# A change to a kernel

A Trainium2 kernel in raw Bass. Each change is traced through the code before it is run; then its result is given, and at the end why.

## The inputs

From the reference program:

~~~python
D_MODEL = 1024
BATCH = 1
SEQ = 256
DEPTH = 2
CHUNK = 64
N_META = 16
N_MIXERS = 2
EPS = 1e-6
GLA_HEADS = 4
GLA_KEY = D_MODEL // 2
GLA_DK = GLA_KEY // GLA_HEADS
GLA_DV = D_MODEL // GLA_HEADS
GLA_GATE_RANK = 16
GLA_TAU = 16.0
GLA_IN = 2 * GLA_KEY + 2 * D_MODEL
ATT_HEADS = 8
ATT_HEAD_DIM = D_MODEL // ATT_HEADS
KV_LATENT = 256
IDX_HEADS = 8
IDX_DIM = 64
TOPK_MAX = 256
Q_BLOCK = 128
DSA_IN = ATT_HEADS * ATT_HEAD_DIM + KV_LATENT + IDX_HEADS * IDX_DIM + IDX_DIM + IDX_HEADS
REL_BUCKETS = 32
REL_MAX_DIST = 128
D_FF = -(-(8 * D_MODEL) // (3 * 256)) * 256
N_GLA = (DEPTH + 1) // 2
N_DSA = DEPTH // 2
N_A = DEPTH // 2
N_B = DEPTH - N_A
LEFT_CHUNKS = 8
BAND = (LEFT_CHUNKS + 1) * CHUNK
PAD = LEFT_CHUNKS * CHUNK
D_RNN = D_MODEL
LRU_BLOCKS = 8
LRU_BW = D_RNN // LRU_BLOCKS
CONV_W = 4
LRU_C = 8.0
N_HEADS = 16
HEAD_DIM = D_MODEL // N_HEADS
MAX_REL = 2 * CHUNK
MIN_REL = -(CHUNK - 1)
NREL = MAX_REL - MIN_REL + 1
D_FF_2 = 4 * D_MODEL
def setup_inputs(seed=0):
    out = dict(first_inputs(seed))
    for name, value in second_inputs(seed + 1).items():
        if name != "x":
            out[name + "_2"] = value
    return out
def setup_inputs(seed=0):
    import zlib
    import numpy as np
    out = dict(_drawn_inputs(seed))
    spreads = {}
    factors = {'dsa_g_kv': 3.384,
     'a_b_gate_2': 8.0,
     'kv_norm_2': 4.582,
     'k_norm_2': 8.0,
     'b_norm_2': 8.0,
     'b_q_norm_2': 8.0,
     'b_rel_bias_2': 7.367}
    for name, (base, spread) in spreads.items():
        noise = np.random.default_rng([zlib.crc32(name.encode()), seed]).standard_normal(out[name].shape)
        drawn = base * np.exp(spread * noise) if base else spread * noise
        out[name] = __import__('jax').numpy.asarray(drawn.astype(out[name].dtype))
    for name, factor in factors.items():
        out[name] = (out[name] * factor).astype(out[name].dtype)
    return out
~~~

## The kernel

This version passes the check below. Parts that the changes do not touch are left out, as marked.

~~~python
from contextlib import ExitStack
import concourse.bass as bass
import numpy as np
from concourse import mybir
F32 = mybir.dt.float32
F32R = mybir.dt.float32r
BF16 = mybir.dt.bfloat16
ALU = mybir.AluOpType
ACT = mybir.ActivationFunctionType
AX = mybir.AxisListType
P = 128
D = 1024
KD = D // P
META = 16
SEQ = 256
# ... lines 16 to 18 left out
GLA_HEADS, GLA_DK, GLA_DV, RANK = 4, 128, 256, 16
# ... lines 20 to 24 left out
IDX_HEADS, IDX_DIM, TOPK = 8, 64, 64
FF2T = 4 * D // P
HEADS2, HD2 = 16, 64
NREL2 = 192
LRU_C = 8.0
# ... lines 30 to 35 stand in the diff
MASKED = -1.0e30
TILES = 8
RING = 4
WARM_UP = 14
AHEAD = 3
PHASES = [("k", 4), ("a1", 1), ("v", 8), ("q", 4), ("r", 8), ("gla_out", 8),
          ("ffn0_in", 2 * FFT), ("ffn0_out", 3 * KD),
# ... lines 43 to 49 stand in the diff
for _name, _n in PHASES:
    FIRST[_name] = UNITS
    UNITS += _n
# ... lines 53 to 59 stand in the diff
    MT[_name] = _m
    _m += _n
COLS = {}
_c = 0
for _name, _n in [("norm_mix0", 8), ("norm_mix1", 8), ("norm_ffn0", 8), ("norm_ffn1", 8), ("norm_final", 8),
                  ("b_a", 4), ("g_out", 8), ("g_kv", 2), ("a_norm", 8), ("conv_w", 32), ("conv_b", 8),
                  ("b_gate", 16), ("lam", 8), ("kv_norm", 8), ("b_norm", 8), ("k_norm", 1), ("q_norm", 1),
# ... lines 67 to 70 left out
C_ID, C_GSEL, C_HSEL, C_PAIR, C_GBRD = 0, 128, 160, 288, 290
C_HBRD = C_GBRD + 512
NCONST = C_HBRD + 1024
# ... lines 74 to 78 left out
        for half in range(2):
            c[64 * half:64 * half + 64, C_HSEL + 16 * m + 2 * m + half] = 1.0
            c[2 * m + half, C_HBRD + P * m + 64 * half:C_HBRD + P * m + 64 * half + 64] = 1.0
    for half in range(2):
# ... lines 83 to 98 left out
    at = (P - 1) - np.arange(P)[:, None] + np.arange(T)[None, :]
    bias1 = rel_bias[bucket_line()[at]].transpose(0, 2, 1)
    at = np.clip(np.arange(SEQ)[None, :] - np.arange(P)[:, None], 0, NREL2 - 1)
# ... lines 102 to 104 left out
def build(nc, hT, weights, cols, w_a2, bias1_rows, bias2_rows, constants, outT):
    ctx = ExitStack()
    with ctx:
# ... lines 108 to 112 left out
        w_hi = sb("w_hi", [P, RING, TILES * P], F32R)
        w_lo = sb("w_lo", [P, RING, TILES * P], F32R)
        h = sb("h", [P, KD, T])
        x_hi = sb("x_hi", [P, KD, T], F32R)
        x_lo = sb("x_lo", [P, KD, T], F32R)
# ... lines 118 to 120 left out
        rstd = sb("rstd", [P, T])
# ... lines 122 to 125 left out
        con = sb("con", [P, NCONST])
        ones = sb("ones", [P, P])
        eps = sb("eps", [P, 2])
# ... lines 129 to 132 left out
        ident = con[:, C_ID:C_ID + P]
        def region():
            stack = ExitStack()
            def get(name, shape, dt=F32):
                return stack.enter_context(nc.sbuf_tensor(name, shape, dt))
            return stack, get
        stack, get = region()
# ... lines 140 to 152 left out
        S = get("S", [P, 2, GLA_HEADS, GLA_DV])
# ... lines 154 to 161 left out
        stack, get = region()
# ... lines 163 to 170 left out
        stack, get = region()
# ... lines 172 to 198 left out
        stack, get = region()
# ... lines 200 to 213 left out
        stack, get = region()
        y_s = get("y_s", [P, 2, SEQ])
        y2_s = get("y2_s", [P, 2, SEQ])
        m_hi = get("m_hi", [P, FF2T, SEQ], F32R)
        m_lo = get("m_lo", [P, FF2T, SEQ], F32R)
        stack.close()
        stack, get = region()
# ... lines 221 to 234 stand in the diff
        lg2 = get("lg2", [P, 2, 2, SEQ])
        pe2 = get("pe2", [P, 2, 2, SEQ])
        pn2 = get("pn2", [P, 2, 2, SEQ])
        pt2 = get("pt2", [P, 2, 2 * SEQ])
        nmx2 = get("nmx2", [P, 2 * HEADS2])
        rs2 = get("rs2", [P, 2 * HEADS2])
        ri2 = get("ri2", [P, 2 * HEADS2])
        o2_hi, o2_lo = xq_hi, xq_lo
        stack.close()
        def bank(name):
            return ctx.enter_context(nc.psum_tensor(name, [P, 512], F32))
        acc = [bank(f"acc{b}") for b in range(4)]
        stat = bank("stat")
        pa = [bank("pa0"), bank("pa1")]
# ... lines 249 to 256 stand in the diff
        hi_ready = sem("hi_ready")
        lo_ready = sem("lo_ready")
        units_used = sem("units_used")
        acc_free = sem("acc_free")
# ... lines 261 to 266 left out
        x_ready = sem("x_ready")
# ... lines 268 to 272 left out
        def s_(name):
            if name not in sems:
                sems[name] = sem(name)
            return sems[name]
        own = [0]
        def own_wait(dve, ins):
            own[0] += 1
            ins.then_inc(dve_own, 1)
            dve.wait_ge(dve_own, own[0])
        def col(name, n=0):
            return par[:, COLS[name] + n:COLS[name] + n + 1]
        def dcol(name, n):
            return par[:, bass.ds(n + COLS[name], 1)]
        def tile_read(phase, n=0):
            return n + (MT[phase] + 1)
        NORMS = ["mix0", "ffn0", "mix1", "ffn1", "final", "mlp0", "att2", "mlp1"]
        NORM = {n: k for k, n in enumerate(NORMS)}
        XN = {"mix0": 0, "ffn0": 1, "mix1": 2, "ffn1": 3, "lru": 4, "mlp0": 5, "att2": 6, "mlp1": 7}
        block = ctx.enter_context(nc.Block())
        @block.sync
        def _(sp):
# ... lines 294 to 312 left out
                sp.wait_ge(acc_free, tile_read("mlp1_out", 2 * quarter + 1))
# ... lines 314 to 316 left out
        def _(pool):
# ... lines 318 to 347 left out
            pool.wait_ge(units_used, FIRST["dsa_c"])
            pool.dma_start(bias1[:, :, :], bias1_rows)\
                .then_inc(s_("bias1_loaded"), 16)
            for t in range(2 * ATT_HEADS):
                hd, qt = t // 2, t % 2
# ... lines 353 to 361 left out
            for norm in ("ffn1", "final"):
                add_squares(norm, xt)
            for half in range(2):
                q = slice(4 * half, 4 * half + 4)
                pool.wait_ge(s_("gate_read"), 4 * half + 4)
                pool.wait_ge(s_("conv_ready"), KD)
                pool.tensor_tensor(b_s[:, q, :], gsig[:, q, SEQ:2 * SEQ], xc[:, q, :], ALU.mult).then_inc(s_("ix"), 1)
            for n in range(KD):
                pool.wait_ge(s_("scanned"), n + 1)
                pool.wait_ge(s_("gelu_ready"), 1 if n < 4 else 2 if n < 7 else 3)
# ... lines 372 to 380 stand in the diff
                if k >= 2:
                    pool.wait_ge(s_("ptr2"), k - 1)
                scale = ri2[:, 2 * k:2 * k + 2].rearrange("p (g a) -> p g a", a=1).to_broadcast([P, 2, n])
                pool.tensor_tensor(pn2[:, k % 2, :, 0:n], pe2[:, k % 2, :, 0:n], scale, ALU.mult)\
# ... lines 385 to 387 left out
        def _(act):
            def split_hi(u, slot, turns):
                act.wait_ge(raw_loaded[slot], 16 * (turns + 1))
                if not (isinstance(u, int) and u < RING):
                    act.wait_ge(units_used, u - RING + 1)
                nc.scalar.copy(w_hi[:, slot, :], w_raw[:, slot, :]).then_inc(hi_ready, 1)
            def ahead(phase, k, stride=0, i=0):
                b = FIRST[phase] + k + AHEAD
                if stride == 0:
                    if b < UNITS:
                        split_hi(b, b % RING, b // RING)
                else:
                    split_hi(b + stride * i, b % RING, b // RING + (stride // RING) * i)
            def make_x(gain, n, tok, dyn=False, hi=x_hi):
                c = dcol(gain, n) if dyn else col(gain, n)
                nn = bass.ds(n, 1) if dyn else slice(n, n + 1)
                nc.scalar.activation(hi[:, nn, tok], h[:, nn, tok], ACT.Copy, scale=c).then_inc(xhi_ready, 1)
            def square(n, tok, dyn=False):
                nn = bass.ds(n, 1) if dyn else slice(n, n + 1)
                nc.scalar.activation(sq[:, nn, tok], h[:, nn, tok], ACT.Square).then_inc(sq_ready, 1)
            def root(norm, tok):
                act.wait_ge(stat_ready, NORM[norm] + 1)
                nc.scalar.activation(std[:, tok], stat[:, 0:tok.stop - tok.start], ACT.Sqrt, bias=eps[:, 0:1], scale=1.0 / D)\
                    .then_inc(std_ready, 1)
            def residual(phase, kunits, gain, tok):
                with act.Fori(0, 2) as i:
                    for j in range(4):
                        for k in range(kunits):
                            ahead(phase, kunits * j + k, 4 * kunits, i)
                        n = 4 * i + j
                        act.wait_ge(acc_free, tile_read(phase, n))
                        square(n, tok, True)
                        if gain:
                            make_x(gain, n, tok, True)
                        if gain == "final_a":
                            nc.scalar.activation(sqg[:, bass.ds(n, 1), tok], h[:, bass.ds(n, 1), tok], ACT.Square,
                                                 scale=dcol("norm_final", n)).then_inc(s_("sqg_ready"), 1)
# ... lines 425 to 477 left out
            nc.scalar.activation(o_std[:, :], stat[0:GLA_HEADS, 0:T], ACT.Sqrt, bias=eps[0:GLA_HEADS, 0:1],
                                 scale=1.0 / GLA_DV).then_inc(s_("ostd_ready"), 1)
# ... lines 480 to 554 left out
            for t in range(2 * ATT_HEADS + 4):
# ... lines 556 to 572 left out
                if t >= 4 and t % 2 == 0:
                    hd = t // 2 - 2
# ... lines 575 to 587 left out
            for n in range(KD):
# ... lines 589 to 591 left out
                nc.scalar.activation(cv[:, n % 2, 0, :], rec[:, n, 0:SEQ], ACT.Identity, scale=col("conv_w", n),
                                     bias=col("conv_b", n)).then_inc(s_("tap0_ready"), 1)
# ... lines 594 to 619 left out
            def gelu(first, stop):
                act.wait_ge(acc_free, tile_read("lru_mix", stop - 1))
# ... lines 622 to 638 left out
            for n in range(KD):
                act.wait_ge(s_("lru_mid"), n + 1)
                nc.scalar.copy(lr_hi[:, n, :], b_s[:, n, :]).then_inc(s_("lr_hi_ready"), 1)
# ... lines 642 to 644 left out
            def relu_mlp(layer, norm):
# ... lines 646 to 651 left out
                def step(i, j):
# ... lines 653 to 655 left out
                    else:
                        root(norm, xt)
                    act.wait_ge(acc_free, tile_read(ph, 4 * i + j))
                    nc.scalar.activation(y2_s[:, j % 2, :], y_s[:, j % 2, :], ACT.Square).then_inc(s_("y2_ready"), 1)
                for j in range(4):
                    step(0, j)
                with act.Fori(1, FF2T // 4) as i:
                    for j in range(4):
                        step(i, j)
# ... lines 665 to 698 stand in the diff
                    if t >= 2:
                        act.wait_ge(s_("norm2"), t - 1)
                    for g in range(2):
                        ins = nc.scalar.activation(pe2[:, t % 2, g, 0:n], lg2[:, t % 2, g, 0:n], ACT.Exp,
                                                   bias=nmx2[:, 2 * t + g:2 * t + g + 1],
                                                   accum_out=rs2[:, 2 * t + g:2 * t + g + 1])
                    ins.then_inc(s_("exp2"), 1)
# ... lines 706 to 712 stand in the diff
                ahead("mlp1_out", k)
        @block.tensor
        def _(pe):
            def unit(u, slot, out, xh, xl, tok, first, last, ntiles=TILES, k0=0, gate=None):
                pe.wait_ge(lo_ready, u + 1)
                for n in range(ntiles):
                    if gate is not None:
                        pe.wait_ge(gate[0], gate[1] + k0 + n + 1)
                    wh = w_hi[:, slot, n * P:(n + 1) * P]
                    wl = w_lo[:, slot, n * P:(n + 1) * P]
                    k = k0 + n
                    nc.tensor.matmul(out, wh, xh[:, k, tok], start=first and n == 0, stop=False)
                    nc.tensor.matmul(out, wh, xl[:, k, tok], start=False, stop=False)
                    ins = nc.tensor.matmul(out, wl, xh[:, k, tok], start=False, stop=last and n == ntiles - 1)
                return ins.then_inc(units_used, 1)
            def four(phase, k, mt, stride, i, xh, xl, tok, gate=None, kunits=1, ktail=TILES, norm=None, norm_at=0):
                n = tok.stop - tok.start
                for j in range(4):
                    m = mt + j + (4 * i if stride else 0)
                    if not (isinstance(m, int) and m < 4):
                        pe.wait_ge(acc_free, m - 3)
                    for c in range(kunits):
                        b = FIRST[phase] + k + kunits * j + c
                        u = b + stride * i if stride else b
                        unit(u, b % RING, acc[j][:, 0:n], xh, xl, tok, c == 0, c == kunits - 1,
                             ktail if c == kunits - 1 else TILES, TILES * c, gate if j == 0 else None)
                    if norm and j == norm_at:
                        sum_squares(*norm)
            def sum_squares(norm, tok):
                if norm == "final":
                    pe.wait_ge(s_("sqg_added"), KD - 1)
                    nc.tensor.matmul(pa[0][:, 0:SEQ], ones[:, :], sqg_sum[:, tok], start=True, stop=True)\
                        .then_inc(s_("sumg_ready"), 1)
                pe.wait_ge(sq_added, (KD - 1) * (NORM[norm] + 1))
                nc.tensor.matmul(stat[:, 0:tok.stop - tok.start], ones[:, :], sqsum[:, tok], start=True, stop=True)\
                    .then_inc(stat_ready, 1)
            def residual(phase, xh, xl, tok, kunits, ktail, gate):
                with pe.Fori(0, 2) as i:
                    four(phase, 0, MT[phase], 4 * kunits, i, xh, xl, tok, gate, kunits, ktail)
            allt, xt = slice(0, T), slice(META, T)
            st = slice(0, SEQ)
            pe.wait_ge(setup, 3)
            def keep_warm(out, count):
                for _ in range(count):
                    nc.tensor.matmul(out[:, 0:P], ones[:, :], ones[:, :], start=True, stop=True)
# ... lines 758 to 892 left out
            for k in range(2):
                u = FIRST["uv"] + k
                pe.wait_ge(lo_ready, u + 1)
                for b in range(3):
                    g = 3 * k + b
                    keys = slice(b * P, min((b + 1) * P, T))
                    out = acc[g % 4][0:keys.stop - keys.start, :]
                    pe.wait_ge(acc_free, MT["uv"] + g - 3)
                    for c in range(2):
                        wh = w_hi[:, u % RING, 4 * c * P:4 * (c + 1) * P]
                        wl = w_lo[:, u % RING, 4 * c * P:4 * (c + 1) * P]
# ... lines 904 to 909 left out
            def scores1(t):
                hd, qt = t // 2, t % 2
# ... lines 912 to 932 left out
            def values1(t):
                hd, qt = t // 2, t % 2
# ... lines 935 to 944 left out
            for t in range(2 * ATT_HEADS + 2):
# ... lines 946 to 949 left out
                if t == 2:
                    pe.wait_ge(acc_free, MT["dsa_out"])
# ... lines 952 to 958 left out
            for e, item in enumerate(LRU_MIX):
                u, k = FIRST["lru_mix"] + e, int(item[1])
                if item[0] == "y":
                    pe.wait_ge(acc_free, MT["lru_mix"] + k - 3)
                    unit(u, u % RING, acc[k % 4][:, 0:SEQ], x_hi, x_lo, xt, True, True)
                    continue
                pe.wait_ge(lo_ready, u + 1)
                if k == 0:
                    pe.wait_ge(s_("std_lru"), 1)
                for j in range(4):
# ... lines 969 to 972 left out
                    for half in range(2):
                        out = gate_bank[j][:, half * SEQ:(half + 1) * SEQ]
                        t0 = (2 * j + half) * P
                        wh = w_hi[:, u % RING, t0:t0 + P]
                        wl = w_lo[:, u % RING, t0:t0 + P]
                        nc.tensor.matmul(out, wh, xc_hi[:, n, :], start=True, stop=False)
                        nc.tensor.matmul(out, wh, xc_lo[:, n, :], start=False, stop=False)
                        ins = nc.tensor.matmul(out, wl, xc_hi[:, n, :], start=False, stop=True)
                    if j < 3:
                        ins.then_inc(s_("gate_psum"), 1)
                ins.then_inc(units_used, 1)
            residual("lru_out", lr_hi, lr_lo, st, 1, TILES, (s_("lr_ready"), 0))
            def relu_mlp(layer, norm):
                ph = f"mlp{layer}_in"
                four(ph, 0, MT[ph], 4, 0, x_hi, x_lo, xt, (x_ready, 8 * XN[norm]), norm=(norm, xt))
                with pe.Fori(1, FF2T // 4) as i:
# ... lines 989 to 1050 stand in the diff
                                     k2[HD2 * g:HD2 * (g + 1), m, 0:n], start=True, stop=True).then_inc(s_("qk2"), 1)
# ... lines 1052 to 1090 stand in the diff
            V = nc.vector
            def split_lo(u, slot):
                dve.wait_ge(hi_ready, u + 1)
                V.tensor_tensor(w_lo[:, slot, :], w_raw[:, slot, :], w_hi[:, slot, :].bitcast(F32), ALU.subtract)\
                    .then_inc(lo_ready, 1)
            def ahead(phase, k, stride=0, i=0):
                b = FIRST[phase] + k + AHEAD
                if stride == 0:
                    if b < UNITS:
                        split_lo(b, b % RING)
                else:
                    split_lo(b + stride * i, b % RING)
            def unit_done(phase, k, stride=0, i=0):
                b = FIRST[phase] + k + 1
                dve.wait_ge(units_used, b + stride * i if stride else b)
            def scaled(out, bank_ap, tok):
                return V.tensor_tensor(out, bank_ap, rstd[:, tok], ALU.mult).then_inc(acc_free, 1)
            def make_x_lo(gain, n, tok, nth, dyn=False, lo=x_lo, hi=x_hi):
# ... lines 1109 to 1111 left out
                V.scalar_tensor_tensor(out=lo[:, nn, tok], in0=h[:, nn, tok], scalar=c,
                                       in1=hi[:, nn, tok].bitcast(F32), op0=ALU.mult, op1=ALU.subtract)\
                    .then_inc(x_ready, 1)
            def inverse(norm, tok):
                dve.wait_ge(std_ready, NORM[norm] + 1)
                V.reciprocal(rstd[:, tok], std[:, tok]).then_inc(rstd_ready, 1)
                dve.wait_ge(rstd_ready, NORM[norm] + 1)
            def residual(phase, kunits, gain, norm, tok):
                n_tok = tok.stop - tok.start
                with dve.Fori(0, 2) as i:
                    for j in range(4):
                        for k in range(kunits - 1):
                            ahead(phase, kunits * j + k, 4 * kunits, i)
                        n = 4 * i + j
                        nn = bass.ds(n, 1)
                        unit_done(phase, kunits * j + kunits - 1, 4 * kunits, i)
                        V.tensor_tensor(h[:, nn, tok], h[:, nn, tok],
                                        acc[j][:, 0:n_tok].rearrange("p (a t) -> p a t", a=1), ALU.add)\
                            .then_inc(acc_free, 1)
                        ahead(phase, kunits * j + kunits - 1, 4 * kunits, i)
                        if gain:
                            make_x_lo(gain, n, tok, XN[norm], True)
# ... lines 1134 to 1162 left out
            for k in range(8):
# ... lines 1164 to 1182 left out
                elif k == 7:
                    for c, (lo, hi) in enumerate(CHUNKS):
                        last = V.tensor_tensor(zabs[:, :, lo:hi], cum[:, :, hi - 1:hi].to_broadcast([P, 4, hi - lo]),
# ... lines 1186 to 1508 left out
            def relu_mlp(layer, norm):
                base = FF2T * layer
                ph = f"mlp{layer}_in"
                def trail(n, j):
                    dve.wait_ge(s_("m_hi_ready"), n + (base + 1))
                    V.tensor_tensor(m_lo[:, bass.ds(n, 1), :], y2_s[:, j % 2:j % 2 + 1, :],
                                    m_hi[:, bass.ds(n, 1), :].bitcast(F32), ALU.subtract).then_inc(s_("m_ready"), 1)
                def turn(i):
                    for j in range(4):
                        unit_done(ph, j, 4, i)
                        V.scalar_tensor_tensor(out=y_s[:, j % 2, :], in0=acc[j][:, 0:SEQ], scalar=0.0, in1=rstd[:, xt],
                                               op0=ALU.max, op1=ALU.mult).then_inc(acc_free, 1)
# ... lines 1521 to 1525 left out
                inverse(norm, xt)
                turn(0)
                with dve.Fori(1, FF2T // 4) as i:
                    turn(i)
# ... lines 1530 to 1575 stand in the diff
                    off = SEQ - n
                    dve.wait_ge(s_("qk2"), 2 * t + 2)
                    if t >= 2:
                        dve.wait_ge(s_("exp2"), t - 1)
                    for g in range(2):
                        hd = 2 * m + g
                        ins = V.scalar_tensor_tensor(out=lg2[:, qt, g, 0:n], in0=score2_bank[qt][g][:, 0:n],
# ... lines 1583 to 1589 stand in the diff
                if t < HEADS2:
                    dve.wait_ge(s_("logits2"), t + 1)
                    V.tensor_reduce(nmx2[:, 2 * t:2 * t + 2], lg2[:, qt, :, 0:n], AX.X, ALU.max, negate=True)\
# ... lines 1593 to 1600 stand in the diff
                for k in range(4):
                    ahead("mlp1_out", 4 * n + k)
                unit_done("mlp1_out", 4 * n + 3)
                last = V.tensor_tensor(h[:, n, xt], h[:, n, xt], acc[n % 4][:, 0:SEQ], ALU.add).then_inc(acc_free, 1)
def pack(w):
    k, m = w.shape
    return w.reshape(k // P, P, m // P, P).transpose(2, 0, 1, 3)
def units(tiles):
    n = tiles.shape[0] // TILES
    return tiles.reshape(n, TILES, P, P).transpose(0, 2, 1, 3).reshape(n, P, TILES * P)
def weight_stream(inp):
    out = np.zeros((UNITS, P, TILES * P), np.float32)
    def put(phase, tiles):
        flat = tiles.reshape(-1, P, P)
        u = units(flat)
        out[FIRST[phase]:FIRST[phase] + len(u)] = u
# ... lines 1617 to 1629 left out
        both = np.stack([w[:FFT], w[FFT:]], axis=1)
# ... lines 1631 to 1640 left out
    put("dsa_q", pack(d[:, 0:s1]))
    put("uk", inp["dsa_w_uk"][0].reshape(2 * ATT_HEADS, P, P))
    put("uv", inp["dsa_w_uv"][0].reshape(2, 4, 2, P, P).transpose(0, 2, 1, 3, 4))
    put("dsa_out", pack(inp["dsa_w_out"][0]))
    w = pack(inp["a_w_in_2"][0])
    put("lru_rec", w[KD:])
    gates = inp["a_w_gate_2"][0].reshape(8, P, 2, P).transpose(0, 2, 1, 3).reshape(2, TILES, P, P)
    put("lru_mix", np.stack([w[int(t[1])] if t[0] == "y" else gates[int(t[1])] for t in LRU_MIX]))
    put("lru_out", pack(inp["a_w_out_2"][0]))
# ... lines 1650 to 1656 stand in the diff
def parameter_columns(inp):
    c = np.zeros((P, NCOLS), np.float32)
    def put(name, v):
        v = np.asarray(v).reshape(-1, P).T
        c[:, COLS[name]:COLS[name] + v.shape[1]] = v
# ... lines 1662 to 1682 left out
    inp = {k: np.asarray(v) for k, v in inputs.items()}
# ... lines 1684 to 1709 left out
~~~

## The check

Each version is built for the chip and then run in the instruction-level simulator with its race detector on. The run must end, and the outputs must be finite and agree with the reference within bounds. A version can fail by a data race, a semaphore race, a deadlock, NaN or inf, wrong values, a read of memory that it has not written, or a refusal by the build. The simulator fills memory that was never written with NaN and refuses most reads of bytes that still belong to an earlier tile.

## Change 1, to the kernel above

~~~diff
--- before.py
+++ after.py
@@ -30,6 +30,7 @@
 CHUNKS = [(0, META)] + [(META + CHUNK * c, META + CHUNK * (c + 1)) for c in range(SEQ // CHUNK)]
 TOKEN_TILES = [(0, META), (META, META + P), (META + P, T)]
 CHUNK_TILE = [(0, 0), (1, 0), (1, CHUNK), (2, 0), (2, CHUNK)]
+STEPS_AFTER_VALUES = [0, 1, 2, 2, 2, 2, 2, 2]
 LINE1 = 400
 NEG_INADMISSIBLE = -1.0e38
 NEG_TAKEN = -3.0e38
@@ -43,7 +44,7 @@
           ("dsa_c", 4), ("dsa_qidx", 4), ("dsa_q", 8), ("uk", 2), ("uv", 2), ("dsa_out", 8),
           ("ffn1_in", 2 * FFT), ("ffn1_out", 3 * KD),
           ("lru_rec", 8), ("lru_mix", 10), ("lru_out", 8), ("mlp0_in", FF2T), ("mlp0_out", 4 * KD),
-          ("kv2", 16), ("q2", 8), ("o2", 8), ("mlp1_in", FF2T), ("mlp1_out", 4 * KD)]
+          ("k2", 8), ("q2", 8), ("v2", 8), ("o2", 8), ("mlp1_in", FF2T), ("mlp1_out", 4 * KD)]
 LRU_MIX = ["g0", "y0", "y1", "g1", "y2", "y3", "y4", "y5", "y6", "y7"]
 LAST_OWN = len(LRU_MIX) - AHEAD
 FIRST, UNITS = {}, 0
@@ -53,7 +54,7 @@
 MT_OF = [("k", 4), ("v", 8), ("q", 4), ("r", 8), ("gla_out", 8), ("ffn0_in", 44), ("ffn0_out", 8),
          ("dsa_c", 4), ("dsa_qidx", 4), ("dsa_q", 8), ("uk", 8), ("uv", 6), ("dsa_out", 8),
          ("ffn1_in", 44), ("ffn1_out", 8), ("lru_rec", 8), ("lru_mix", 8), ("lru_out", 8),
-         ("mlp0_in", 32), ("mlp0_out", 8), ("kv2", 16), ("q2", 8), ("o2", 8), ("mlp1_in", 32),
+         ("mlp0_in", 32), ("mlp0_out", 8), ("k2", 8), ("q2", 8), ("o2", 8), ("mlp1_in", 32),
          ("mlp1_out", 8)]
 MT, _m = {}, 0
 for _name, _n in MT_OF:
@@ -221,14 +222,19 @@
         xq_hi = get("xq_hi", [P, KD, SEQ], F32R)
         xq_lo = get("xq_lo", [P, KD, SEQ], F32R)
         k2 = get("k2", [P, KD, SEQ])
-        k2sq = get("k2sq", [P, KD, SEQ])
-        v2_T = get("v2_T", [P, KD, SEQ])
         v2 = get("v2", [P, 2, D])
         q2 = get("q2", [P, KD, SEQ])
-        q2sq = get("q2sq", [P, KD, SEQ])
+        sq2 = get("sq2", [P, 4, SEQ])
+        sq2_hi = get("sq2_hi", [P, 4, SEQ], F32R)
+        sq2_lo = get("sq2_lo", [P, 4, SEQ], F32R)
+        hsel = get("hsel", [P, P], F32R)
+        hbrd = get("hbrd", [HEADS2, D], F32R)
+        rstd_tok = get("rstd_tok", [P, 2])
         k2std = get("k2std", [HEADS2, SEQ])
         k2rs = get("k2rs", [HEADS2, SEQ])
-        q2std = get("q2std", [P, 2 * HEADS2])
+        k2rs_hi = get("k2rs_hi", [HEADS2, SEQ], F32R)
+        k2rs_lo = get("k2rs_lo", [HEADS2, SEQ], F32R)
+        q2std = get("q2std", [HEADS2, SEQ])
         q2rs = get("q2rs", [P, 2 * HEADS2])
         gkq = get("gkq", [P, 1])
         bias2 = get("bias2", [P, HEADS2, SEQ])
@@ -249,8 +255,7 @@
         pt = bank("pt")
         spread_bank = [pa[0], pt, acc[2], acc[3]]
         gate_bank = [pa[0], pa[1], pt, stat]
-        score2_bank = [[pa[0], pa[1]], [pt, stat]]
-        trans2 = [acc[2], acc[3]]
+        score2_bank = [[pa[0], pa[1]], [stat, acc[1]]]
         trans1 = [pt, stat]
         state_bank = [[acc[2], acc[3]], [pa[0], pa[1]], [pt, stat], [pa[0], pa[1]], [pt, stat]]
         raw_loaded = [sem(f"raw_loaded{s}") for s in range(RING)]
@@ -372,9 +377,13 @@
                 pool.tensor_tensor(b_s[:, n, :], t_s[:, n, :], gelu_s[:, n, :], ALU.mult).then_inc(s_("lru_mid"), 1)
             for norm in ("mlp0", "att2"):
                 add_squares(norm, xt)
-            pool.wait_ge(units_used, FIRST["kv2"])
+            pool.wait_ge(units_used, FIRST["k2"])
             pool.dma_start(bias2[:, :, :], bias2_rows)\
                 .then_inc(s_("bias2_loaded"), 16)
+            for i in range(2 * KD):
+                pool.wait_ge(s_("sq2_hi_ready"), i + 1)
+                pool.tensor_tensor(sq2_lo[:, i % 4, :], sq2[:, i % 4, :], sq2_hi[:, i % 4, :].bitcast(F32),
+                                   ALU.subtract).then_inc(s_("sq2_lo_ready"), 1)
             for k in range(HEADS2):
                 n = SEQ if k % 2 else P
                 pool.wait_ge(s_("ri2_ready"), k + 1)
@@ -665,34 +674,43 @@
                 lead(FF2T - 1, 3)
             relu_mlp(0, "mlp0")
             residual("mlp0_out", 4, "kv_norm", xt)
-            for m in range(16):
-                ahead("kv2", m)
+            def square2(i, src):
+                if i >= 4:
+                    act.wait_ge(s_("sq2_added"), i - 3)
+                nc.scalar.activation(sq2[:, i % 4, :], src, ACT.Square).then_inc(s_("sq2_ready"), 1)
+                act.wait_ge(s_("sq2_ready"), i + 1)
+                nc.scalar.copy(sq2_hi[:, i % 4, :], sq2[:, i % 4, :]).then_inc(s_("sq2_hi_ready"), 1)
+            for m in range(KD):
+                ahead("k2", m)
                 if m == 0:
                     root("att2", xt)
-                if m < KD:
-                    nc.scalar.activation(xq_hi[:, m, :], h[:, m, xt], ACT.Copy, scale=col("b_norm", m))\
-                        .then_inc(s_("xq_hi_ready"), 1)
-                    act.wait_ge(acc_free, tile_read("kv2", m))
-                    nc.scalar.activation(k2sq[:, m, :], k2[:, m, :], ACT.Square).then_inc(s_("k2sq_ready"), 1)
-                elif m == 13:
+                nc.scalar.activation(xq_hi[:, m, :], h[:, m, xt], ACT.Copy, scale=col("b_norm", m))\
+                    .then_inc(s_("xq_hi_ready"), 1)
+                act.wait_ge(acc_free, tile_read("k2", m))
+                square2(m, k2[:, m, :])
+                if m == 0:
+                    nc.scalar.copy(hsel[:, :], con[:, C_HSEL:C_HSEL + P]).then_inc(s_("hsel_ready"), 1)
+                if m == 5:
+                    nc.scalar.copy(hbrd[:, :], con[0:HEADS2, C_HBRD:C_HBRD + D]).then_inc(s_("hbrd_ready"), 1)
+            for m in range(KD):
+                ahead("q2", m)
+                act.wait_ge(acc_free, tile_read("q2", m))
+                square2(KD + m, q2[:, m, :])
+                if m == 0:
                     act.wait_ge(s_("k2ss_ready"), 1)
                     nc.scalar.activation(k2std[:, :], stat[0:HEADS2, 0:SEQ], ACT.Sqrt, bias=eps[0:HEADS2, 0:1],
                                          scale=1.0 / HD2).then_inc(s_("k2std_ready"), 1)
-            for m in range(KD):
-                ahead("q2", m)
-                act.wait_ge(acc_free, tile_read("q2", m))
-                nc.scalar.activation(q2sq[:, m, :], q2[:, m, :], ACT.Square).then_inc(s_("q2sq_ready"), 1)
-            act.wait_ge(s_("q2ss_ready"), 1)
-            nc.scalar.activation(q2std[:, :], stat[:, 0:2 * HEADS2], ACT.Sqrt, bias=eps[:, 1:2])\
-                .then_inc(s_("q2std_ready"), 1)
-            for t in range(HEADS2 + 5):
+                if m == 1:
+                    act.wait_ge(s_("k2rs_ready"), 1)
+                    nc.scalar.copy(k2rs_hi[:, :], k2rs[:, :]).then_inc(s_("k2rs_hi_ready"), 1)
+            def attention_step(t):
                 if 3 <= t < HEADS2 + 3:
                     k = t - 3
                     act.wait_ge(s_("ptr2"), k + 1)
                     if k >= 2:
                         act.wait_ge(s_("pv2"), k - 1)
                     c = 2 * SEQ if k % 2 else 2 * P
-                    nc.scalar.copy(pt2[:, k % 2, 0:c], trans2[k % 2][:, 0:c]).then_inc(s_("pt2_ready"), 1)
+                    nc.scalar.copy(pt2[:, k % 2, 0:c], pt[:, 0:c]).then_inc(s_("pt2_ready"), 1)
                 if t < HEADS2:
                     n = SEQ if t % 2 else P
                     act.wait_ge(s_("max2"), t + 1)
@@ -706,7 +724,26 @@
                 if t >= 5 and t % 2:
                     m = (t - 5) // 2
                     act.wait_ge(s_("pv2"), 2 * m + 2)
-                    nc.scalar.copy(o2_hi[:, m, :], acc[m % 2][:, 0:SEQ]).then_inc(s_("o2_hi_ready"), 1)
+                    nc.scalar.copy(o2_hi[:, m, :], acc[2 + m % 2][:, 0:SEQ]).then_inc(s_("o2_hi_ready"), 1)
+            t = 0
+            for k in range(KD):
+                ahead("v2", k)
+                if k == 0:
+                    act.wait_ge(s_("q2ss_ready"), 1)
+                    nc.scalar.activation(q2std[:, :], pt[0:HEADS2, 0:SEQ], ACT.Sqrt, bias=eps[0:HEADS2, 1:2])\
+                        .then_inc(s_("q2std_ready"), 1)
+                if k % 2:
+                    dims = slice(k // 2 * SEQ, (k // 2 + 1) * SEQ)
+                    act.wait_ge(units_used, FIRST["v2"] + k + 1)
+                    act.wait_ge(s_("rstd_turned"), 1)
+                    for b in range(2):
+                        nc.scalar.activation(v2[:, b, dims], acc[0][:, b * SEQ:(b + 1) * SEQ], ACT.Copy,
+                                             scale=rstd_tok[:, b:b + 1]).then_inc(s_("v2_copied"), 1)
+                for _ in range(STEPS_AFTER_VALUES[k]):
+                    attention_step(t)
+                    t += 1
+            for t in range(t, HEADS2 + 5):
+                attention_step(t)
             residual("o2", 1, "mlp_norm1", xt)
             relu_mlp(1, "mlp1")
             for k in range(4 * KD):
@@ -989,62 +1026,86 @@
                     four(ph, 0, MT[ph], 4, i, x_hi, x_lo, xt)
                 residual(f"mlp{layer}_out", m_hi, m_lo, st, 4, TILES, (s_("m_ready"), FF2T * layer))
             relu_mlp(0, "mlp0")
-            four("kv2", 0, MT["kv2"], 4, 0, x_hi, x_lo, xt, (x_ready, 8 * XN["att2"]), norm=("att2", xt))
-            with pe.Fori(1, 3) as i:
-                four("kv2", 0, MT["kv2"], 4, i, x_hi, x_lo, xt)
-            pe.wait_ge(s_("k2sq_ready"), 8)
+            def head_squares(i, out):
+                m = i % KD
+                sel = hsel[:, 16 * m:16 * m + 16]
+                if i == 0:
+                    pe.wait_ge(s_("hsel_ready"), 1)
+                pe.wait_ge(s_("sq2_lo_ready"), i + 1)
+                nc.tensor.matmul(out[0:HEADS2, 0:SEQ], sel, sq2_hi[:, i % 4, :], start=(m == 0), stop=False)
+                ins = nc.tensor.matmul(out[0:HEADS2, 0:SEQ], sel, sq2_lo[:, i % 4, :], start=False, stop=(m == KD - 1))
+                ins.then_inc(s_("sq2_added"), 1)
+            def spread_key_scale(m):
+                if m >= 2:
+                    pe.wait_ge(s_("k2n_ready"), m - 1)
+                sel = hbrd[:, P * m:P * (m + 1)]
+                if m == 0:
+                    pe.wait_ge(s_("hbrd_ready"), 1)
+                nc.tensor.matmul(pa[m % 2][:, 0:SEQ], sel, k2rs_hi[:, :], start=True, stop=False)
+                nc.tensor.matmul(pa[m % 2][:, 0:SEQ], sel, k2rs_lo[:, :], start=False, stop=True)\
+                    .then_inc(s_("k2rs_spread"), 1)
             for m in range(KD):
-                ins = nc.tensor.matmul(stat[0:HEADS2, 0:SEQ], con[:, C_HSEL + 16 * m:C_HSEL + 16 * m + 16],
-                                       k2sq[:, m, :], start=(m == 0), stop=(m == KD - 1))
-            ins.then_inc(s_("k2ss_ready"), 1)
-            four("kv2", 12, MT["kv2"] + 12, 0, 0, x_hi, x_lo, xt)
-            def query_squares(m):
-                pe.wait_ge(s_("q2sq_ready"), m + 1)
-                for qt in range(2):
-                    ins = nc.tensor.matmul(stat[:, qt * HEADS2 + 2 * m:qt * HEADS2 + 2 * m + 2],
-                                           q2sq[:, m, qt * P:(qt + 1) * P], con[:, C_PAIR:C_PAIR + 2],
-                                           start=True, stop=True)
-                if m == KD - 1:
-                    ins.then_inc(s_("q2ss_ready"), 1)
-            def values_to_tokens(g):
-                b, half = g // 2, g % 2
-                if g:
-                    pe.wait_ge(s_("v2_copied"), g)
-                else:
-                    pe.wait_ge(acc_free, MT["q2"])
-                for k in range(4):
-                    ins = nc.tensor.transpose(pt[:, k * P:(k + 1) * P], v2_T[:, 4 * half + k, b * P:(b + 1) * P],
-                                              ident)
-                ins.then_inc(s_("v2_psum"), 1)
-            pe.wait_ge(s_("k2std_ready"), 1)
+                u = FIRST["k2"] + m
+                pe.wait_ge(acc_free, MT["k2"] + m - 3)
+                unit(u, u % RING, acc[m % 4][:, 0:SEQ], x_hi, x_lo, xt, True, True,
+                     gate=(x_ready, 8 * XN["att2"]) if m == 0 else None)
+                if m == 0:
+                    sum_squares("att2", xt)
+                if m >= 3:
+                    head_squares(m - 3, stat)
+                if m == 5:
+                    for b in range(2):
+                        ins = nc.tensor.transpose(pt[:, b * P:(b + 1) * P], rstd[:, META + b * P:META + (b + 1) * P],
+                                                  ident)
+                    ins.then_inc(s_("rstd_psum"), 1)
             for m in range(KD):
                 u = FIRST["q2"] + m
                 pe.wait_ge(acc_free, MT["q2"] + m - 3)
                 unit(u, u % RING, acc[m % 4][:, 0:SEQ], xq_hi, xq_lo, st, True, True,
                      gate=(s_("xq_ready"), 0) if m == 0 else None)
-                pe.wait_ge(s_("k2rs_ready"), 1)
+                if m == 0:
+                    for i in (5, 6, 7):
+                        head_squares(i, stat)
+                    pe.wait_ge(s_("sq2_added"), KD)
+                    pe.nop().then_inc(s_("k2ss_ready"), 1)
+                if m == 2:
+                    pe.wait_ge(s_("rstd_turned"), 1)
                 if m >= 2:
-                    pe.wait_ge(s_("k2n_ready"), m - 1)
-                nc.tensor.matmul(pa[m % 2][:, 0:SEQ], con[0:HEADS2, C_HBRD + P * m:C_HBRD + P * (m + 1)], k2rs[:, :],
-                                 start=True, stop=True).then_inc(s_("k2rs_spread"), 1)
-                if m:
-                    query_squares(m - 1)
-                if m in (2, 4):
-                    values_to_tokens(m // 2 - 1)
-            query_squares(KD - 1)
-            for g in (2, 3):
-                values_to_tokens(g)
-            pe.wait_ge(acc_free, MT["o2"])
+                    head_squares(KD + m - 2, pt)
+                if m == 3:
+                    pe.wait_ge(s_("k2rs_lo_ready"), 1)
+                if 3 <= m < 7:
+                    spread_key_scale(2 * m - 6)
+                    spread_key_scale(2 * m - 5)
+            def value_unit(k):
+                u = FIRST["v2"] + k
+                pe.wait_ge(lo_ready, u + 1)
+                if k == 0:
+                    pe.wait_ge(acc_free, tile_read("q2", 4))
+                elif k % 2 == 0:
+                    pe.wait_ge(s_("v2_copied"), k)
+                for c in range(4):
+                    n = 4 * (k % 2) + c
+                    wh = w_hi[:, u % RING, 2 * c * P:2 * (c + 1) * P]
+                    wl = w_lo[:, u % RING, 2 * c * P:2 * (c + 1) * P]
+                    for b in range(2):
+                        keys = slice(META + b * P, META + (b + 1) * P)
+                        out = acc[0][:, b * SEQ:(b + 1) * SEQ]
+                        nc.tensor.matmul(out, x_hi[:, n, keys], wh, start=(n == 0 and b == 0), stop=False)
+                        nc.tensor.matmul(out, x_lo[:, n, keys], wh, start=False, stop=False)
+                        ins = nc.tensor.matmul(out, x_hi[:, n, keys], wl, start=False,
+                                               stop=(n == KD - 1 and b == 1))
+                ins.then_inc(units_used, 1)
             def scores2(t):
                 m, qt = t // 2, t % 2
                 n = SEQ if qt else P
                 if t == 0:
                     pe.wait_ge(s_("k2n_ready"), KD)
+                    pe.wait_ge(acc_free, tile_read("q2", KD - 1))
                 if t >= 2:
                     pe.wait_ge(s_("logits2"), t - 1)
                 elif t == 1:
-                    pe.wait_ge(s_("v2_copied"), 4)
-                    pe.wait_ge(s_("q2std_ready"), 1)
+                    pe.wait_ge(s_("q2rs_ready"), 1)
                 for g in range(2):
                     nc.tensor.matmul(score2_bank[qt][g][:, 0:n],
                                      q2[HD2 * g:HD2 * (g + 1), m, qt * P:(qt + 1) * P],
@@ -1052,39 +1113,72 @@
             def transpose2(t):
                 blocks = 2 if t % 2 else 1
                 pe.wait_ge(s_("norm2"), t + 1)
-                if t >= 2:
-                    pe.wait_ge(s_("pt2_ready"), t - 1)
+                if t:
+                    pe.wait_ge(s_("pt2_ready"), t)
                 for g in range(2):
                     for b in range(blocks):
                         c = (g * blocks + b) * P
-                        ins = nc.tensor.transpose(trans2[t % 2][:, c:c + P], pn2[:, t % 2, g, b * P:(b + 1) * P], ident)
+                        ins = nc.tensor.transpose(pt[:, c:c + P], pn2[:, t % 2, g, b * P:(b + 1) * P], ident)
                 ins.then_inc(s_("ptr2"), 1)
             def values2(t):
                 m, qt = t // 2, t % 2
                 blocks = qt + 1
                 pe.wait_ge(s_("pt2_ready"), t + 1)
+                pe.wait_ge(s_("v2_copied"), m // 2 * 2 + 2)
                 if m >= 2 and qt == 0:
                     pe.wait_ge(s_("o2_ready"), m - 1)
                 for g in range(2):
                     hd = 2 * m + g
                     for b in range(blocks):
                         c = (g * blocks + b) * P
-                        ins = nc.tensor.matmul(acc[m % 2][HD2 * g:HD2 * (g + 1), qt * P:(qt + 1) * P],
+                        ins = nc.tensor.matmul(acc[2 + m % 2][HD2 * g:HD2 * (g + 1), qt * P:(qt + 1) * P],
                                                v2[:, b, hd * HD2:(hd + 1) * HD2], pt2[:, qt, c:c + P],
                                                start=(b == 0), stop=(b == blocks - 1))
                 ins.then_inc(s_("pv2"), 1)
-            scores2(0)
-            for t in range(HEADS2 + 3):
-                if t + 1 < HEADS2:
-                    scores2(t + 1)
-                if t < 3:
-                    keep_warm(acc[0], 4)
-                if 2 <= t < HEADS2 + 2:
-                    transpose2(t - 2)
-                if t >= 3:
-                    values2(t - 3)
-            pe.wait_ge(s_("o2_ready"), 8)
-            residual("o2", o2_hi, o2_lo, st, 1, TILES, None)
+            def attention_step(t):
+                if t < HEADS2:
+                    scores2(t)
+                if 3 <= t < HEADS2 + 3:
+                    transpose2(t - 3)
+                if t >= 4:
+                    values2(t - 4)
+            t = 0
+            for k in range(KD):
+                value_unit(k)
+                if k == 0:
+                    head_squares(2 * KD - 2, pt)
+                    head_squares(2 * KD - 1, pt)
+                    pe.wait_ge(s_("sq2_added"), 2 * KD)
+                    pe.nop().then_inc(s_("q2ss_ready"), 1)
+                if k == 1:
+                    pe.wait_ge(s_("q2std_ready"), 1)
+                    for b in range(2):
+                        ins = nc.tensor.transpose(stat[:, b * HEADS2:(b + 1) * HEADS2],
+                                                  q2std[:, b * P:(b + 1) * P], con[0:HEADS2, C_ID:C_ID + HEADS2])
+                    ins.then_inc(s_("q2std_turned"), 1)
+                for _ in range(STEPS_AFTER_VALUES[k]):
+                    attention_step(t)
+                    t += 1
+            for t in range(t, HEADS2 + 4):
+                attention_step(t)
+            pe.wait_ge(s_("logits2"), HEADS2)
+            for n in range(KD):
+                pe.wait_ge(s_("o2_ready"), n + 1)
+                for j in range(2):
+                    u = FIRST["o2"] + j
+                    if n == 0:
+                        pe.wait_ge(lo_ready, u + 1)
+                    wh = w_hi[:, u % RING, n * P:(n + 1) * P]
+                    wl = w_lo[:, u % RING, n * P:(n + 1) * P]
+                    nc.tensor.matmul(acc[j][:, 0:SEQ], wh, o2_hi[:, n, :], start=(n == 0), stop=False)
+                    nc.tensor.matmul(acc[j][:, 0:SEQ], wh, o2_lo[:, n, :], start=False, stop=False)
+                    ins = nc.tensor.matmul(acc[j][:, 0:SEQ], wl, o2_hi[:, n, :], start=False, stop=(n == KD - 1))
+                    if n == KD - 1:
+                        ins.then_inc(units_used, 1)
+            for j in (2, 3):
+                u = FIRST["o2"] + j
+                unit(u, u % RING, acc[j][:, 0:SEQ], o2_hi, o2_lo, st, True, True)
+            four("o2", 4, MT["o2"] + 4, 0, 0, o2_hi, o2_lo, st)
             relu_mlp(1, "mlp1")
         @block.vector
         def _(dve):
@@ -1530,46 +1624,46 @@
                 trail(FF2T - 1, 3)
             relu_mlp(0, "mlp0")
             residual("mlp0_out", 4, "kv_norm", "att2", xt)
-            ahead("kv2", 0)
+            ahead("k2", 0)
             inverse("att2", xt)
             V.tensor_tensor(gkq[:, :], col("k_norm"), col("q_norm"), ALU.mult).then_inc(s_("gkq_ready"), 1)
-            for m in range(16):
-                unit_done("kv2", m)
-                scaled(k2[:, m, :] if m < KD else v2_T[:, m - KD, :], acc[m % 4][:, 0:SEQ], xt)
+            for m in range(KD):
+                unit_done("k2", m)
+                scaled(k2[:, m, :], acc[m % 4][:, 0:SEQ], xt)
                 if m:
-                    ahead("kv2", m)
-                if m < KD:
-                    dve.wait_ge(s_("xq_hi_ready"), m + 1)
-                    V.scalar_tensor_tensor(out=xq_lo[:, m, :], in0=h[:, m, xt], scalar=col("b_norm", m),
-                                           in1=xq_hi[:, m, :].bitcast(F32), op0=ALU.mult, op1=ALU.subtract)\
-                        .then_inc(s_("xq_ready"), 1)
-                elif m == 15:
-                    dve.wait_ge(s_("k2std_ready"), 1)
-                    V.reciprocal(k2rs[:, :], k2std[:, :]).then_inc(s_("k2rs_ready"), 1)
+                    ahead("k2", m)
+                dve.wait_ge(s_("xq_hi_ready"), m + 1)
+                V.scalar_tensor_tensor(out=xq_lo[:, m, :], in0=h[:, m, xt], scalar=col("b_norm", m),
+                                       in1=xq_hi[:, m, :].bitcast(F32), op0=ALU.mult, op1=ALU.subtract)\
+                    .then_inc(s_("xq_ready"), 1)
+                if m == 6:
+                    dve.wait_ge(s_("rstd_psum"), 1)
+                    V.tensor_copy(rstd_tok[:, :], pt[:, 0:SEQ].rearrange("p (b t) -> p b t", b=2)[:, :, 0])\
+                        .then_inc(s_("rstd_turned"), 1)
             dve.wait_ge(s_("gkq_ready"), 1)
-            def copy_values(g):
-                b, half = g // 2, g % 2
-                dve.wait_ge(s_("v2_psum"), g + 1)
-                V.tensor_copy(v2[:, b, half * 512:(half + 1) * 512], pt[:, :]).then_inc(s_("v2_copied"), 1)
+            def scale_key(m):
+                dve.wait_ge(s_("k2rs_spread"), m + 1)
+                V.scalar_tensor_tensor(out=k2[:, m, :], in0=k2[:, m, :], scalar=gkq[:, 0:1], in1=pa[m % 2][:, 0:SEQ],
+                                       op0=ALU.mult, op1=ALU.mult).then_inc(s_("k2n_ready"), 1)
             for m in range(KD):
                 unit_done("q2", m)
                 scaled(q2[:, m, :], acc[m % 4][:, 0:SEQ], xt)
+                if m == 1:
+                    dve.wait_ge(s_("k2std_ready"), 1)
+                    V.reciprocal(k2rs[:, :], k2std[:, :]).then_inc(s_("k2rs_ready"), 1)
+                if 3 <= m < 7:
+                    scale_key(2 * m - 6)
+                    scale_key(2 * m - 5)
                 ahead("q2", m)
-                dve.wait_ge(s_("k2rs_spread"), m + 1)
-                V.scalar_tensor_tensor(out=k2[:, m, :], in0=k2[:, m, :], scalar=gkq[:, 0:1], in1=pa[m % 2][:, 0:SEQ],
-                                       op0=ALU.mult, op1=ALU.mult).then_inc(s_("k2n_ready"), 1)
-                if m in (2, 4):
-                    copy_values(m // 2 - 1)
-            for g in (2, 3):
-                copy_values(g)
-            dve.wait_ge(s_("q2std_ready"), 1)
-            own_wait(dve, V.reciprocal(q2rs[:, :], q2std[:, :]))
-            dve.wait_ge(s_("bias2_loaded"), 16)
+                if m == 1:
+                    dve.wait_ge(s_("k2rs_hi_ready"), 1)
+                    V.tensor_tensor(k2rs_lo[:, :], k2rs[:, :], k2rs_hi[:, :].bitcast(F32), ALU.subtract)\
+                        .then_inc(s_("k2rs_lo_ready"), 1)
             def trail_heads(m):
                 dve.wait_ge(s_("o2_hi_ready"), m + 1)
-                V.tensor_tensor(o2_lo[:, m, :], acc[m % 2][:, 0:SEQ], o2_hi[:, m, :].bitcast(F32), ALU.subtract)\
+                V.tensor_tensor(o2_lo[:, m, :], acc[2 + m % 2][:, 0:SEQ], o2_hi[:, m, :].bitcast(F32), ALU.subtract)\
                     .then_inc(s_("o2_ready"), 1)
-            for t in range(HEADS2 + 1):
+            def attention_step(t):
                 if t < HEADS2:
                     m, qt = t // 2, t % 2
                     n = SEQ if qt else P
@@ -1583,7 +1677,7 @@
                                                      scalar=q2rs[:, qt * HEADS2 + hd:qt * HEADS2 + hd + 1],
                                                      in1=bias2[:, hd, off:off + n], op0=ALU.mult, op1=ALU.add)
                     ins.then_inc(s_("logits2"), 1)
-                if t:
+                if 1 <= t <= HEADS2:
                     k = t - 1
                     dve.wait_ge(s_("exp2"), k + 1)
                     V.reciprocal(ri2[:, 2 * k:2 * k + 2], rs2[:, 2 * k:2 * k + 2]).then_inc(s_("ri2_ready"), 1)
@@ -1593,8 +1687,19 @@
                         .then_inc(s_("max2"), 1)
                 if t >= 6 and t % 2 == 0:
                     trail_heads((t - 6) // 2)
-            for m in range(KD - 2, KD):
-                trail_heads(m)
+            t = 0
+            for k in range(KD):
+                ahead("v2", k)
+                if k == 1:
+                    dve.wait_ge(s_("q2std_turned"), 1)
+                    V.reciprocal(q2rs[:, :], stat[:, 0:2 * HEADS2]).then_inc(s_("q2rs_ready"), 1)
+                    dve.wait_ge(s_("q2rs_ready"), 1)
+                    dve.wait_ge(s_("bias2_loaded"), 16)
+                for _ in range(STEPS_AFTER_VALUES[k]):
+                    attention_step(t)
+                    t += 1
+            for t in range(t, HEADS2 + 5):
+                attention_step(t)
             residual("o2", 1, "mlp_norm1", "mlp1", xt)
             relu_mlp(1, "mlp1")
             for n in range(KD):
@@ -1650,7 +1755,8 @@
     for layer in range(2):
         put(f"mlp{layer}_in", pack(inp["w_up_2"][layer]))
         put(f"mlp{layer}_out", pack(inp["w_down_2"][layer]))
-    put("kv2", pack(inp["w_kv_2"]))
+    put("k2", pack(inp["w_kv_2"])[0:KD])
+    put("v2", pack(inp["w_kv_2"])[KD:].reshape(4, 2, 2, 4, P, P).transpose(0, 2, 3, 1, 4, 5))
     put("q2", pack(inp["b_w_q_2"][0]))
     put("o2", pack(inp["b_w_o_2"][0]))
     return out
~~~

### Trace

1. Hunks in order.
 - `STEPS_AFTER_VALUES` is new and sums to 13.
 - `kv2` becomes `k2` (8 units) and `v2` (8, after `q2`). UNITS is unchanged; MT loses 8 tiles.
 - SBUF: `k2sq`, `v2_T`, `q2sq` go; `sq2*`, `hsel`, `hbrd`, `rstd_tok`, `k2rs_hi/lo` arrive; `q2std` is [16,256].
 - PSUM: odd scores move to `[stat, acc[1]]`, transposes to `pt` alone, values to `acc[2..3]`, V projection to `acc[0]`.
 - Pool: `sq2_lo` loop. Scalar: `square2`, copies, interleaved steps. Tensor: `head_squares`, `spread_key_scale`, `value_unit`, steps, o2 loop. Vector: matching edits. Host: `k2`/`v2` packing.

2. Space. Removed: 3 × 8 KiB. Added: 12 KiB `sq2*`, 0.5 `hsel`, 4 `hbrd`, 2 `k2rs_hi/lo`, about 1 for `q2std`. The region shrinks. Its base overlaps mlp0's `m_hi`. Is `xq_hi` written too early? `root("att2")` precedes it and waits `stat_ready`, issued after k2 unit 0, behind every mlp0_out matmul; matmuls complete in program order according to the Trainium skill's TensorE page. `bias2` waits `units_used` at FIRST["k2"]. Closed.

3. The `sq2` ring of 4. Square i≥4 waits `sq2_added` ≥ i-3, so head_squares(i-4) is complete; that one waited `sq2_lo_ready` i-3, so the pool's read of the slot is done too. The scalar self read is covered by `act.wait_ge(s_("sq2_ready"), i + 1)`. Does it lock? Scalar k2 m=4 needs 1, given at PE m=3; m=7 needs 4, at PE m=6. q2 m=0 (i=8) needs 5: head_squares(4) at k2 m=7. i=9 needs 6: head_squares(5) in q2 m=0. i=15 needs 12: head_squares(11) at q2 m=5. No cycle.

4. Completeness of the sums. k2: PE m=3..7 gives 0..4, then 5,6,7. q2: m=2..7 gives 8..13, then 14,15 after value unit 0. The start flag falls on i=0 and i=8, stop on 7 and 15. Can the nop signal too early? A nop is no completion signal by itself, but `pe.wait_ge(s_("sq2_added"), KD)` stands before it, and that counter rises on the matmuls.

5. `stat` users in turn: att2 sum; `root` reads; head_squares(0) waits `sq2_lo_ready`, which descends from `k2`, scaled by `rstd`, made after `std_ready`. Then `k2std` reads after `k2ss_ready`. The `q2std` transpose waits `q2std_ready`, later in the scalar FIFO than `k2std`. The vector reciprocal reads after `q2std_turned`, and scores2(1) waits `q2rs_ready`. All ordered.

6. `pt`: rstd transposes at k2 m=5. PE has passed acc_free MT+2, so `rstd` is written. Vector m=6 waits `rstd_psum` and copies columns 0 and 128, token scales because `rstd` is equal across partitions. head_squares(8) is preceded by the `rstd_turned` wait. `q2std` reads `pt` after `q2ss_ready`; transpose2 comes after PE waited `q2std_ready`. Later transposes wait `pt2_ready` ≥ t, so copy t-1 is finished.

7. Key scale. Vector q2 m=1: `k2std_ready`, reciprocal, `ahead`, then `k2rs_hi_ready`. Scalar m=1 needs q2 tile 1 scaled (earlier on vector) and `k2rs_ready` (earlier too). Scalar m=0's `k2ss_ready` needs the k2 squares and no q2 square. PE m=3 waits `k2rs_lo_ready`, produced at vector m=1. Spread pairs 0..7 run at m=3..6 on both sides; spread m waits `k2n_ready` m-1. In-place `k2` writes come after all eight key squares were summed. `hbrd` and `hsel` are copied by the scalar and waited before first use. Matmul pairs are both F32R.

8. V packing: reshape (4,2,2,4) is (group, m parity, k half, kk); the transpose gives (group, k half, kk, parity). The unit holds tile 2c+parity, matching `2 * c * P:2 * (c + 1) * P` and `n = 4 * (k % 2) + c`. start is set only for n=0, b=0. Does b=1 accumulate stale data? The Trainium skill's PSUM page has that start clearing the whole bank's bits on the written quadrants, all four here, so b=1's first write overwrites. b=0 gets no stop, b=1's last matmul has it; that page says the last flag has no observed effect on hardware.

9. `acc[0]`: value unit 0 waits tile_read("q2",4), its last q2 tile. Even k waits `v2_copied` ≥ k; the scalar's odd k-1 makes exactly k. The scalar copy waits units_used v2+k+1 and `rstd_turned`. Scores2(0) waits all eight q2 reads, freeing acc[1..3]; `k2n_ready` 8 frees pa.

10. Interleave. Cumulative steps: 0,1,3,5,7,9,11,13 on three engines. At k=1 PE runs step 0 after `q2std_ready` (scalar k=0). Vector step 0 needs scores 0; scalar step 0 needs max2 1. PE value 2 needs `v2_copied` 2, made before scalar step 0. Weight lo for v2+k comes from vector iteration k-3, whose split waits on an already used slot.
 Middle step t=8: scores2 needs logits2 7; transpose2(5) needs norm2 6 (ri2 at vector step 6) and pt2_ready 5; values2(4) needs pt2_ready 5 (scalar step 7), v2_copied 4 (scalar k=3, while this is PE k=5), and o2_ready 1 (vector step 6). Scalar step 8 waits ptr2 6 from the same PE step; no wait points back. t=12 at k=7 needs v2_copied 6, from k=5. t=16 needs 8, from scalar k=7.

11. Tail. PE steps end at 19, values2(15). Scalar o2_hi 7 is at t=19; vector trail 7 at t=20, inside `range(t, HEADS2 + 5)`. Does the value matmul overwrite a bank still being evacuated? Values2(2m) waits `o2_ready` m-1, covering head pair m-2, same parity.

12. o2: acc[1] is free by `logits2` 16, acc[0] by v2_copied 8, acc[2..3] by o2_ready 8. lo for o2+0,1,2 comes at v2 k=5,6,7; the scalar's k=7 needs only units v2+0..6. o2+3 comes after vector reads unit 0, which PE finishes without it. units_used increments stay in order. `four("o2",4,MT+4)` waits MT+1..MT+4, given by the residual adds.

13. Same-engine reads and shapes: `q2rs` is read after its own semaphore wait. The `q2std` transpose has K=16 with a 16×16 identity, and lands at column b*16+head, as logits index it. The eps column and no-scale form are retained, so the folded 1/8 factor survives.

14. No fault found. Riskiest access: single `pt` reused every step, closed by `pe.wait_ge(s_("pt2_ready"), t)`; and acc[0] reuse, closed by `v2_copied`. The sync loop and some left-out lines are unseen, and builder rules for the new K=16 and 16-column F32R matmuls are not settled by print. The forecast is a pass.

Verdict before the run: it passes the check (chance of passing: 82 in 100).

### Result

The version passed the check. It also gave the right result on a Trainium2 chip.

## Why change 1 passed

A near version failed with a data race:

~~~text
PsumBankConflict: PSUM bank conflict (core 0): PE WRITE(pa0) and the earlier PE WRITE(pa0) both use PSUM bank 5, partitions 0-31, and nothing orders them: the earlier instruction is PE instruction #7487 and engine PE is only synchronized with PE instructions through #7472. PSUM collision: two Tensor Engine matmuls from different row tiles (stationary operands at SBUF partitions 0 and 64, tiling mode 64x128) write the same PSUM bank quadrant (partitions 0-127 and 0-127) without ordering. The PE array runs different row tiles of one tiling mode concurrently; on trn2 this is NRT error 1004 (PSUM_COLLISION) at 4 or more fp32 columns per matmul and silently wrong sums at 1-2 columns.
[cut]
~~~

From that version to this one (the hunks that bear on the fault; 11 others are left out):

~~~diff
--- before.py
+++ after.py
@@ -257,5 +256,5 @@
         spread_bank = [pa[0], pt, acc[2], acc[3]]
         gate_bank = [pa[0], pa[1], pt, stat]
-        trans2 = [pt, stat]
+        score2_bank = [[pa[0], pa[1]], [stat, acc[1]]]
         trans1 = [pt, stat]
         state_bank = [[acc[2], acc[3]], [pa[0], pa[1]], [pt, stat], [pa[0], pa[1]], [pt, stat]]
@@ -1105,6 +1105,8 @@
                 if t >= 2:
                     pe.wait_ge(s_("logits2"), t - 1)
+                elif t == 1:
+                    pe.wait_ge(s_("q2rs_ready"), 1)
                 for g in range(2):
-                    nc.tensor.matmul(pa[qt][:, g * SEQ:g * SEQ + n],
+                    nc.tensor.matmul(score2_bank[qt][g][:, 0:n],
                                      q2[HD2 * g:HD2 * (g + 1), m, qt * P:(qt + 1) * P],
                                      k2[HD2 * g:HD2 * (g + 1), m, 0:n], start=True, stop=True).then_inc(s_("qk2"), 1)
@@ -1161,4 +1162,5 @@
             for t in range(t, HEADS2 + 4):
                 attention_step(t)
+            pe.wait_ge(s_("logits2"), HEADS2)
             for n in range(KD):
                 pe.wait_ge(s_("o2_ready"), n + 1)
@@ -1672,5 +1674,5 @@
                     for g in range(2):
                         hd = 2 * m + g
-                        ins = V.scalar_tensor_tensor(out=lg2[:, qt, g, 0:n], in0=pa[qt][:, g * SEQ:g * SEQ + n],
+                        ins = V.scalar_tensor_tensor(out=lg2[:, qt, g, 0:n], in0=score2_bank[qt][g][:, 0:n],
                                                      scalar=q2rs[:, qt * HEADS2 + hd:qt * HEADS2 + hd + 1],
                                                      in1=bias2[:, hd, off:off + n], op0=ALU.mult, op1=ALU.add)
~~~

`scores2` contracts over 64 rows: `HD2 * g:HD2 * (g + 1)` starts at partition 0 for g=0 and 64 for g=1, two row tiles. The Trainium skill's PSUM page says different row tiles may not access one bank at the same time and that software must synchronize them. Nothing waits between the two heads.

The near version wrote both heads into `pa[qt][:, g * SEQ:g * SEQ + n]`, disjoint columns of one bank. Its message names pa0, stationary partitions 0 and 64 and tiling mode 64x128; the pair is likely the two heads of an even step.

Here `score2_bank = [[pa[0], pa[1]], [stat, acc[1]]]` gives each head its own bank, and the vector engine reads `score2_bank[qt][g]`. Step t reuses the pair only after `pe.wait_ge(s_("logits2"), t - 1)`.

The old kernel also had separate banks, `[pt, stat]` for odd steps. This change needs `pt` for transposes, so it takes `acc[1]`, possible because V now fills only the two halves of `acc[0]`. First use of `acc[1]` waits `tile_read("q2", KD - 1)`, first score use of `stat` waits `q2rs_ready`, and the o2 matmuls wait `logits2` at `HEADS2`.

The trace in hindsight. The forecast was right. Steps 5, 9 and 12 decided most of it: they close the handovers of `stat`, `pa` and `acc[1]` into the scores and of `acc[1]` out of them. The trace left one risk untested: it lists the banks `[stat, acc[1]]` in step 1 but never asks why the two heads, at partitions 0 and 64, need separate ones, which is where the near version broke.

The factor 1/8 in step 13 rests on left-out lines for `eps`. Step 14 left open whether the builder takes the new 16-row and 16-column F32R matmuls; the pass settles that it does, and the chip run gave the right result.

To carry over. When a change moves matmul outputs between PSUM banks, check the start partition of each stationary operand: two matmuls from different row tiles of one tiling mode, here 64-row heads at partitions 0 and 64, that write the same bank quadrant need different banks, or a wait or an explicit drain between them, even with disjoint columns.
